# A change to a kernel

A Trainium2 kernel in Tile. Each change is traced through the code before it is run; then its result is given, and at the end why.

## The inputs

From the reference program:

~~~python
D_MODEL = 1024
BATCH = 1
SEQ = 512
DEPTH = 2
N_A_LAYERS = DEPTH // 2
N_B_LAYERS = DEPTH - N_A_LAYERS
HEAD_DIM = 64
MIX_WIDTH = D_MODEL
MEM_HEADS = 4
MEM_WIDTH = MEM_HEADS * HEAD_DIM
N_MEM = 256
LRU_WIDTH = MIX_WIDTH - MEM_WIDTH
LRU_BLOCKS = 6
LRU_BLOCK = LRU_WIDTH // LRU_BLOCKS
CONV_WIDTH = 4
LRU_C = 8.0
SWA_Q_HEADS = (MIX_WIDTH - MEM_WIDTH) // HEAD_DIM
SWA_KV_HEADS = 4
SWA_GROUP = SWA_Q_HEADS // SWA_KV_HEADS
KV_WIDTH = SWA_KV_HEADS * HEAD_DIM
WINDOW = 128
BLOCK = 128
ROPE_DIM = HEAD_DIM // 4
ROPE_THETA = 500000.0
D_FF = -(-8 * D_MODEL // (3 * 256)) * 256
A_IN_WIDTH = 2 * LRU_WIDTH + MEM_WIDTH
B_IN_WIDTH = SWA_Q_HEADS * HEAD_DIM + MEM_WIDTH
EPS = 1e-6
NEG_INF = -1e30
DEPTH_2 = 1
GRID_W = 64
CTX_LEN = 256
D_MIX = D_MODEL
D_MLSTM = D_MIX // 2
MLSTM_HEADS = 4
MLSTM_DH = D_MLSTM // MLSTM_HEADS
QKV_BLOCK = 4
N_QKV_BLOCKS = D_MLSTM // QKV_BLOCK
CONV_K = 3
CHUNK = 128
D_FOURIER = D_MIX - D_MLSTM
FOURIER_GROUPS = 4
N_EXPERT_GROUPS = 4
def setup_inputs(seed=0):
    out = dict(first_inputs(seed))
    for name, value in second_inputs(seed + 1).items():
        if name != "x":
            out[name + "_2"] = value
    return out
def setup_inputs(seed=0):
    import zlib
    import numpy as np
    out = dict(_drawn_inputs(seed))
    spreads = {}
    factors = {'b_gate_r': 4.741,
     'b_gate_i': 3.34,
     'sinks': 3.397,
     'ctx_2': 2.859,
     'b_ada_2': 3.359,
     'g_pre_mix_2': 3.141,
     'g_post_mix_2': 3.848,
     'g_post_ffn_2': 8.0,
     'conv_b_2': 4.97,
     'mlstm_norm_w_2': 7.524,
     'mlstm_skip_2': 8.0,
     'b_router_group_2': 4.276,
     'b_router_expert_2': 8.0}
    for name, (base, spread) in spreads.items():
        noise = np.random.default_rng([zlib.crc32(name.encode()), seed]).standard_normal(out[name].shape)
        drawn = base * np.exp(spread * noise) if base else spread * noise
        out[name] = jnp.asarray(drawn.astype(out[name].dtype))
    for name, factor in factors.items():
        out[name] = (out[name] * factor).astype(out[name].dtype)
    return out
~~~

## The kernel

This version passes the check below. Parts that the changes do not touch are left out, as marked.

~~~python
import math
import numpy as np
import concourse.bass as bass
import concourse.tile as tile
from concourse import mybir
F32 = mybir.dt.float32
F32R = mybir.dt.float32r
I32 = mybir.dt.int32
AF = mybir.ActivationFunctionType
ALU = mybir.AluOpType
AX = mybir.AxisListType
PSUM = bass.MemoryType.PSUM
DRAM = bass.MemoryType.DRAM
P = 128
T = 512
D = 1024
NM = 256
DFF = 2816
EPS = 1e-6
NEG = -1e30
FFN_PARTS = [(0, 8), (8, 7), (15, 7)]
HEAD_ORDER = [0, 3, 1, 4, 2, 5, 6, 9, 7, 10, 8, 11]
Q_PERM = np.concatenate([np.arange(h * 64, h * 64 + 64) for h in HEAD_ORDER])
def _cols(v):
    return np.ascontiguousarray(v.reshape(-1, P).T)
def _feat(x):
    n = x.shape[0]
    return np.ascontiguousarray(x.T.reshape(-1, P, n).transpose(1, 0, 2))
def _wchunks(w, width=256):
    k, m = w.shape
    return np.ascontiguousarray(w.reshape(k // P, P, m // width, width).transpose(2, 1, 0, 3))
VEC = {}
CST = {}
CS1 = {}
CS2 = {}
NE = 16
ORDER_F = [0, 1, 2, 3, 4, 5]
ORDER_B = [1, 0, 5, 4, 3, 2]
def _pack(parts, table):
    at = 0
    out = []
    for name, a in parts:
        table[name] = (at, a.shape[1])
        at += a.shape[1]
        out.append(a)
    return np.ascontiguousarray(np.concatenate(out, 1))
def _consts():
# ... lines 48 to 52 left out
    C = np.ones((P, T), f)
    S = np.zeros((P, T), f)
# ... lines 55 to 77 left out
    def blk(x):
        return x.reshape(4, P, T).transpose(1, 0, 2).reshape(P, 4 * T).astype(f)
# ... lines 80 to 92 left out
def _consts3():
    f = np.float32
    m = np.arange(P)
    lt = (m[:, None] < m[None, :]).astype(f)
    io = np.broadcast_to(np.arange(4, dtype=f), (P, 4))
    eb = np.broadcast_to((np.arange(NE) * T).astype(f), (P, NE))
    return np.ascontiguousarray(np.concatenate([lt, io, eb], 1))
def _sincos():
    f = np.float32
    q = D // 4
    freq = (f(1.0) / (f(10000.0) ** (np.arange(q, dtype=f) / f(q)))).astype(f)
    rows, cols = T // 64, 64
    r = np.arange(rows, dtype=f)[:, None] * freq
    c = np.arange(cols, dtype=f)[:, None] * freq
    er = np.concatenate([np.sin(r), np.cos(r)], -1)
    ec = np.concatenate([np.sin(c), np.cos(c)], -1)
    emb = np.concatenate([np.broadcast_to(er[:, None], (rows, cols, D // 2)),
                          np.broadcast_to(ec[None], (rows, cols, D // 2))], -1)
    return emb.reshape(T, D).astype(f)
def _bdiag(w):
    out = np.zeros((4, P, P), w.dtype)
    w = w.reshape(4, 32, 4, 4)
    for b in range(32):
        out[:, 4 * b:4 * b + 4, 4 * b:4 * b + 4] = w[:, b]
    return np.ascontiguousarray(out.transpose(1, 0, 2))
def prep(i):
# ... lines 119 to 188 left out
    a["b_rt"] = np.ascontiguousarray(np.concatenate([i["b_router_group_2"][0], i["b_router_expert_2"][0]])[None])
    g = i["w_gate_2"][0].reshape(NE, 8, P, T)
    u = i["w_up_2"][0].reshape(NE, 8, P, T)
    a["w_gu"] = np.ascontiguousarray(np.concatenate([g, u], 3).transpose(0, 2, 1, 3))
    a["w_dn"] = np.ascontiguousarray(i["w_down_2"][0].reshape(NE, 4, P, D).transpose(0, 2, 1, 3))
    tab = D + np.arange(NE * T, dtype=np.int32)
    a["tab0"] = np.ascontiguousarray(tab.reshape(NE * T, 1))
    a["dest"] = np.ascontiguousarray(
        (np.arange(T, dtype=np.int32).reshape(4, P).T[:, :, None] * 2 + np.arange(2, dtype=np.int32)).reshape(P, 8))
    return a
class Kern:
    def __init__(self, tc, I, O, tap=None):
        self.tc, self.nc, self.I, self.O = tc, tc.nc, I, O
        self.tapf = tap
        self.fake = None
    def tap(self, name, ap):
        if self.tapf and name in self.O:
            self.nc.sync.dma_start(self.O[name], ap)
    def v(self, name):
        s, n = VEC[name]
        return self.vec[:, s:s + n]
    def c(self, name):
        if name in CST:
            s, n = CST[name]
            return self.cst[:, s:s + n]
        s, n = CS1[name]
        return self.cst1[:, s:s + n]
    def X1(self, shape, dt=F32):
        return self.px.tile([P, *shape], dt, name="X1")
    def split(self, hi, lo, src, scale=None):
        nc = self.nc
        if scale is None:
            nc.scalar.copy(hi, src)
            nc.vector.tensor_sub(lo, src, hi.bitcast(F32))
        else:
            nc.scalar.activation(hi, src, AF.Copy, scale=scale)
            nc.vector.scalar_tensor_tensor(lo, src, scale, hi.bitcast(F32), op0=ALU.mult, op1=ALU.subtract)
    def mm3(self, ps, wh, wl, xh, xl, start, stop):
        mm = self.nc.tensor.matmul
        mm(ps, lhsT=wh, rhs=xh, start=start, stop=False)
        mm(ps, lhsT=wh, rhs=xl, start=False, stop=False)
        mm(ps, lhsT=wl, rhs=xh, start=False, stop=stop)
    def wload(self, src, K, gain=None):
        nc = self.nc
        raw = self.pw.tile([P, K, 256], F32, name="wraw", bufs=self.rawb)
        nc.sync.dma_start(raw, src)
        out = []
        for k0 in range(0, K, 4):
            n = min(4, K - k0)
            hi = self.pw.tile([P, 4, 256], F32R, name="whi", bufs=self.wbufs)
            lo = self.pw.tile([P, 4, 256], F32R, name="wlo", bufs=self.wbufs)
            if gain is None:
                self.split(hi[:, :n], lo[:, :n], raw[:, k0:k0 + n])
            else:
                for k in range(n):
                    self.split(hi[:, k], lo[:, k], raw[:, k0 + k], gain[:, k0 + k:k0 + k + 1])
            out.append((hi, lo))
        return out
    def dense(self, chunks, K, xh, xl, N, evac, first=4, gain=None, order=None):
        M = len(chunks) * 2
# ... lines 249 to 252 left out
        while i < M:
# ... lines 254 to 257 left out
            for m in grp:
                if m // 2 not in loaded:
                    loaded[m // 2] = self.wload(chunks[m // 2], K, gain)
                ps.append(self.pps.tile([P, T], F32, name="mm", bufs=6))
            for k in range(K):
                for m, p in zip(grp, ps):
                    hi, lo = loaded[m // 2][k // 4]
                    o = (m % 2) * P
                    self.mm3(p[:, :N], hi[:, k % 4, o:o + P], lo[:, k % 4, o:o + P], xh[:, k, :N], xl[:, k, :N],
                             k == 0, k == K - 1)
            for m, p in zip(grp, ps):
                evac(m, p[:, :N])
    def rsqrt(self, y, x, w):
        nc = self.nc
        t = self.pt.tile([P, w], I32, name="rs_t", bufs=2)
        a = self.pt.tile([P, w], F32, name="rs_a", bufs=2)
        nc.vector.tensor_scalar(t, x.bitcast(I32), 1, None, op0=ALU.logical_shift_right)
        nc.vector.tensor_scalar(y.bitcast(I32), t, -1.0, 1597463007.0, op0=ALU.mult, op1=ALU.add)
        for _ in range(3):
            nc.vector.tensor_mul(a, y, y)
            nc.vector.scalar_tensor_tensor(a, a, -0.5, x, op0=ALU.mult, op1=ALU.mult)
            nc.vector.scalar_tensor_tensor(y, a, 1.5, y, op0=ALU.add, op1=ALU.mult)
    def rstd_row(self, accs, N, out, dim=D):
        nc = self.nc
        nt = N // P
        ps = self.pps.tile([P, T], F32, name="ax", bufs=2)
# ... lines 284 to 287 left out
        x = self.pt.tile([P, 4], F32, name="rs_x", bufs=2)
        y = self.pt.tile([P, 4], F32, name="rs_y", bufs=2)
        nc.vector.tensor_scalar(x[:, :nt], ps[:, :nt], 1.0 / dim, EPS, op0=ALU.mult, op1=ALU.add)
        self.rsqrt(y[:, :nt], x[:, :nt], nt)
        dg = self.pt.tile([P, 4, P], F32, name="tmp", bufs=self.tb)
        nc.vector.tensor_mul(dg[:, :nt], self.c("ident")[:, None, :].to_broadcast([P, nt, P]),
                             y[:, :nt, None].to_broadcast([P, nt, P]))
        ps2 = self.pps.tile([P, T], F32, name="ax", bufs=2)
        nc.tensor.matmul(ps2[:, :N], lhsT=self.ones, rhs=dg[:, :nt].rearrange("p a b -> p (a b)"), start=True, stop=True)
        nc.scalar.copy(out, ps2[:, :N])
    def tmp(self, n=T):
        t = self.pt.tile([P, T], F32, name="tmp", bufs=self.tb)
        return t[:, :n]
    def sq_acc(self, acc, src, first):
        nc = self.nc
        if first:
            nc.scalar.activation(acc, src, AF.Square)
        else:
            s = self.tmp(acc.shape[-1])
            nc.scalar.activation(s, src, AF.Square)
            nc.gpsimd.tensor_add(acc, acc, s)
    def acc_tile(self, n=T):
        t = self.pt.tile([P, T], F32, name="acc", bufs=2)
        return t[:, :n]
    def row_tile(self, n=T):
        t = self.pt.tile([P, T], F32, name="rrow", bufs=2)
        return t[:, :n]
    def post_norm(self, mix, acc, gain, h, next_gain, last=None):
# ... lines 316 to 319 left out
        if last is None:
            xh = self.p1.tile([P, 8, T], F32R, name="xh")
            xl = self.p1.tile([P, 8, T], F32R, name="xl")
        acc2 = self.acc_tile() if last is None else last
        for c in range(8):
            t = self.tmp()
            nc.vector.scalar_tensor_tensor(t, mix[:, c], gain[:, c:c + 1], rr, op0=ALU.mult, op1=ALU.mult)
            (nc.gpsimd if c % 2 else nc.vector).tensor_add(h[:, c], h[:, c], t)
            if last is None:
                self.split(xh[:, c], xl[:, c], h[:, c], None if next_gain is None else next_gain[:, c:c + 1])
            self.sq_acc(acc2, h[:, c], c == 0)
        if last is not None:
            return acc2
        rr2 = self.row_tile()
        self.rstd_row([acc2], T, rr2)
        return xh, xl, rr2
    def out_proj(self, chunks, yh, yl):
        mix = self.X1([8, T])
        acc = self.acc_tile()
        def evac(m, ps):
            self.sq_acc(acc, ps, m == 0)
            self.nc.vector.tensor_copy(mix[:, m], ps)
        self.dense(chunks, 8, yh, yl, T, evac)
        return mix, acc
    def ffn(self, l, xh, xl, rr):
# ... lines 345 to 348 left out
        for p, (s, n) in enumerate(FFN_PARTS):
            ah = self.p1.tile([P, 8, T], F32R, name="ah")
            al = self.p1.tile([P, 8, T], F32R, name="al")
            gt = {}
            def evac(m, ps):
                j = m // 2
                t = self.tmp()
                if m % 2 == 0:
                    nc.vector.tensor_mul(t, ps, rr)
                    nc.scalar.activation(t, t, AF.Silu)
                    gt[j] = t
                else:
                    nc.vector.tensor_mul(t, ps, rr)
                    (nc.gpsimd if j % 2 else nc.vector).tensor_mul(t, t, gt.pop(j))
                    self.split(ah[:, j], al[:, j], t)
# ... lines 364 to 368 left out
            def evac2(m, ps):
                if p == 0:
                    nc.vector.tensor_copy(mix[:, m], ps)
                else:
                    nc.vector.tensor_add(mix[:, m], mix[:, m], ps)
                if last:
                    self.sq_acc(acc, mix[:, m], m == 0)
            self.dense([self.I[f"w_fo{l}_{p}"][j] for j in range(4)], n, ah, al, T, evac2, first=2)
        return mix, acc
    def mem_kv(self):
# ... lines 379 to 381 left out
        mh = self.p1.tile([P, 8, NM], F32R, name="ah")
        ml = self.p1.tile([P, 8, NM], F32R, name="al")
# ... lines 384 to 390 left out
        for l in range(2):
            mk = self.p1.tile([P, 2, NM], F32, name=f"mk{l}")
            mv = self.p1.tile([P, 2, 256], F32, name=f"mv{l}")
            self.mk.append(mk)
            self.mv.append(mv)
            def evac(m, ps):
                if m < 2:
                    nc.vector.tensor_mul(mk[:, m], ps, rr)
                    return
                t = self.tmp(NM)
                nc.vector.tensor_mul(t, ps, rr)
                pt = self.pps.tile([P, T], F32, name="ax", bufs=2)
                for b in range(2):
                    nc.tensor.transpose(pt[:, b * P:(b + 1) * P], t[:, b * P:(b + 1) * P], self.c("ident"))
                nc.scalar.copy(mv[:, :, (m - 2) * P:(m - 1) * P], pt[:, :256].rearrange("p (b f) -> p b f", b=2))
            self.dense([self.I[f"w_mem{l}"][j] for j in range(2)], 8, mh, ml, NM, evac)
    def pv_evac(self, pls, yh, yl, c):
        for r, ps in enumerate(pls):
            s = slice(64 * r, 64 * r + 64)
            self.nc.scalar.copy(yh[s, c], ps[s])
            self.nc.vector.tensor_sub(yl[s, c], ps[s], yh[s, c].bitcast(F32))
    def mem_attn(self, l, mq, yh, yl):
        nc = self.nc
        mk, mv = self.mk[l], self.mv[l]
        for c in range(2):
            pts = [self.p1.tile([P, 2, T], F32, name="pT", bufs=2) for _ in range(2)]
            for tp in range(2):
                pss = [self.pps.tile([P, 2, NM], F32, name="mm", bufs=6) for _ in range(2)]
# ... lines 419 to 423 left out
                for r in range(2):
                    ps = pss[r]
                    st = self.pt.tile([P, 3, 2], F32, name="at_s", bufs=3)
                    nc.vector.reduce_max(st[:, 0], ps, axis=AX.X)
                    nc.vector.tensor_scalar(st[:, 0], st[:, 0], -0.125, None, op0=ALU.mult)
                    e = self.pt.tile([P, 2, NM], F32, name="tmp", bufs=self.tb)
# ... lines 430 to 433 left out
                    px = self.pps.tile([P, 2, 2, P], F32, name="ax", bufs=2)
# ... lines 435 to 440 left out
            for r in range(2):
                ps = self.pps.tile([P, T], F32, name="mm", bufs=6)
# ... lines 443 to 446 left out
    def log_sigmoid_cols(self, out, x, n):
        nc = self.nc
        t = self.p1.tile([P, 4, n], F32, name="ls")
# ... lines 450 to 462 left out
    def layer_a(self, h):
        nc = self.nc
        I = self.I
        xh = self.p1.tile([P, 8, T], F32R, name="xh")
        xl = self.p1.tile([P, 8, T], F32R, name="xl")
# ... lines 468 to 474 left out
        kv = self.p1.tile([P, 4, T], F32, name="kv")
        wg = kv[:, :3].rearrange("p a (b c) -> p (a b) c", b=4).rearrange("p (a j) c -> p a j c", j=2)
        nc.sync.dma_start(wg, I["w_gate"])
        lam = self.p1.tile([P, 3, 6], F32, name="lam")
# ... lines 479 to 481 left out
        hb = self.p1.tile([P, 2, 6], F32, name="hb")
# ... lines 483 to 486 left out
        sc = self.p1.tile([P, 8, T], F32, name="ah")
        av, vv, zv = {}, {}, {}
        mq = hs[:, 6:8]
        def lru1(c):
# ... lines 491 to 498 left out
            pr = [self.pps.tile([P, T], F32, name="ax", bufs=2) for _ in range(2)]
# ... lines 500 to 513 left out
        def lru2(c):
            z, v, a = zv[c], vv[c], av[c]
            nc.scalar.activation(z, z, AF.Sqrt)
            nc.vector.memset(z[:, 0:1], 1.0)
            nc.vector.scalar_tensor_tensor(v, v, 0.5, z, op0=ALU.mult, op1=ALU.mult)
            nc.vector.tensor_tensor_scan(hs[:, c], a, v, 0.0, op0=ALU.mult, op1=ALU.add)
        xrs = {}
        st = {}
        def evac(m, ps):
# ... lines 523 to 530 left out
            elif m < 8:
                nc.vector.tensor_mul(mq[:, m - 6], ps, rr)
                if m == 7:
                    st["yh"] = self.p1.tile([P, 8, T], F32R, name="ah")
                    st["yl"] = self.p1.tile([P, 8, T], F32R, name="al")
# ... lines 536 to 552 left out
    def rope(self, out, src):
        nc = self.nc
        ps = self.pps.tile([P, T], F32, name="ax", bufs=2)
        nc.tensor.matmul(ps, lhsT=self.c("perm"), rhs=src, start=True, stop=True)
        t = self.tmp()
        nc.vector.tensor_mul(t, ps, self.c("ropes"))
        nc.gpsimd.tensor_mul(out, src, self.c("ropec"))
        nc.gpsimd.tensor_add(out, out, t)
    def layer_b(self, h, xh, xl, rr, acc2):
        nc = self.nc
        I = self.I
        kv = self.p1.tile([P, 4, T], F32, name="kv")
        kT = kv[:, :2]
        vt = kv[:, 2:].rearrange("p a (b c) -> p (a b) c", b=2)
        sk = self.p1.tile([P, 12], F32, name="sk")
        nc.sync.dma_start(sk, I["sinks"].to_broadcast([P, 12]))
        def evac_kv(m, ps):
            t = self.tmp()
            nc.vector.tensor_mul(t, ps, rr)
            if m < 2:
                self.rope(kT[:, m], t)
                return
            pt = self.pps.tile([P, 4, P], F32, name="ax", bufs=2)
            for b in range(4):
                nc.tensor.transpose(pt[:, b], t[:, b * P:(b + 1) * P], self.c("ident"))
            nc.scalar.copy(vt[:, :, (m - 2) * P:(m - 1) * P], pt)
        self.dense([I["w_kv"][j] for j in range(2)], 8, xh, xl, T, evac_kv, gain=self.v("norm_kv"))
        qm = self.X1([8, T])
        yh = self.p1.tile([P, 8, T], F32R, name="ah")
        yl = self.p1.tile([P, 8, T], F32R, name="al")
        def swa(c):
            kc = c // 3
            pls = [self.pps.tile([P, T], F32, name="mm", bufs=6) for _ in range(2)]
            skc = sk[:, 2 * c:2 * c + 2]
            for np_ in range(2):
                pss = [self.pps.tile([P, 2, 256], F32, name="mm", bufs=6) for _ in range(2)]
# ... lines 589 to 595 left out
                for r in range(2):
                    ps = pss[r]
                    e = self.pt.tile([P, 2, 256], F32, name="tmp", bufs=self.tb)
                    st = self.pt.tile([P, 5, 2], F32, name="sw_s", bufs=3)
# ... lines 600 to 614 left out
                    px = self.pps.tile([P, 2, 2, P], F32, name="ax", bufs=2)
                    pT = self.pt.tile([P, 2, 2, P], F32, name="tmp", bufs=self.tb)
# ... lines 617 to 633 left out
        def evac_q(m, ps):
            if m >= 6:
                nc.vector.tensor_mul(qm[:, m], ps, rr)
                if m == 7:
                    self.mem_attn(1, qm[:, 6:8], yh, yl)
                return
            t = self.tmp()
            nc.vector.tensor_mul(t, ps, rr)
            self.rope(qm[:, m], t)
            swa(m)
# ... lines 644 to 649 left out
        for f in range(2):
            po = self.p1.tile([P, 4, T], F32, name="kv")
# ... lines 652 to 656 left out
    def c2(self, name):
        s, n = CS2[name]
        return self.cst2[:, s:s + n]
    def ada_start(self):
        nc = self.nc
        self.sc = self.pt.tile([P, 2, 8], F32, name="silc")
        for j, n in enumerate(("c", "c_ctx")):
            nc.scalar.activation(self.sc[:, j], self.v(n), AF.Silu)
        self.ada_next = 0
    def ada_step(self):
# ... lines 667 to 671 left out
        raw = self.pw.tile([P, 8, 256], F32, name="wraw", bufs=self.rawb)
        nc.sync.dma_start(raw, self.I["w_ada"][j])
        for w in range(2 if j < 8 else 1):
# ... lines 675 to 681 left out
            ps = self.pps.tile([P, T], F32, name="ax", bufs=2)
# ... lines 683 to 687 left out
            else:
                r, o = divmod((j - 8) * 256, D)
                ro = self.pt.tile([1, 3, 256], F32, name="rowt", bufs=1)
# ... lines 691 to 699 left out
    def conv3(self, out, x, n, st):
        nc = self.nc
        for c in range(4):
            y = self.tmp(n)
            nc.scalar.activation(y, x[:, c], AF.Identity, bias=self.v("conv_b_2")[:, c:c + 1],
                                 scale=self.v("conv2_w1")[:, c:c + 1])
            nc.vector.scalar_tensor_tensor(y[:, 1:], x[:, c, :n - 1], self.v("conv2_w0")[:, c:c + 1], y[:, 1:],
                                           op0=ALU.mult, op1=ALU.add)
            nc.vector.scalar_tensor_tensor(y[:, :n - 1], x[:, c, 1:], self.v("conv2_w2")[:, c:c + 1], y[:, :n - 1],
                                           op0=ALU.mult, op1=ALU.add)
            nc.scalar.activation(out[:, c], y, AF.Silu)
    def features(self, xm, act, n, q, k, v, G, c0):
        nc = self.nc
        for w, (src, dst) in enumerate(((act, q), (act, k), (xm, v))):
            for c in range(4):
                ps = self.pps.tile([P, T], F32, name="mm", bufs=6)
                nc.tensor.matmul(ps[:, :n], lhsT=self.wqkv[:, w, c], rhs=src[:, c], start=True, stop=True)
                nc.scalar.copy(dst[:, c], ps[:, :n])
        ps = self.pps.tile([P, T], F32, name="ax", bufs=2)
        for w, src in enumerate((q, k, v)):
# ... lines 720 to 726 left out
        for t in range(n // P):
            for src, dst in ((k, self.ktok), (v, self.vext)):
                px = self.pps.tile([P, 4, P], F32, name="mm", bufs=6)
# ... lines 730 to 732 left out
    def mix_in(self, h, acc):
        nc, tc, I = self.nc, self.tc, self.I
        gs = self.pm.tile([P, 2, 8], F32, name="gs")
        for w in range(2):
            nc.vector.scalar_tensor_tensor(gs[:, w], self.modc[:, w, 8:16], 1.0, self.v("g_pre_mix_2"),
                                           op0=ALU.add, op1=ALU.mult)
        def modulate(dh, dl, src, w, n, rr):
            for c in range(8):
                t = self.tmp(n)
                sh = self.modc[:, w, c:c + 1]
                nc.vector.scalar_tensor_tensor(t, src[:, c], gs[:, w, c:c + 1], rr, op0=ALU.mult, op1=ALU.mult)
                nc.scalar.activation(dh[:, c], t, AF.Identity, bias=sh)
                nc.vector.scalar_tensor_tensor(dl[:, c], t, sh, dh[:, c].bitcast(F32), op0=ALU.add, op1=ALU.subtract)
        with tc.tile_pool(name="pa", bufs=1) as pa, tc.tile_pool(name="pw2", bufs=1) as pw:
            self.pw = pw
            self.wqkv = pa.tile([P, 3, 4, P], F32, name="wqkv")
            nc.sync.dma_start(self.wqkv, I["w_qkv"])
            self.wif = pa.tile([P, 12, P], F32, name="wif")
            nc.sync.dma_start(self.wif, I["w_if"])
            wfo = self.pt.tile([P, 4, P], F32, name="tmp", bufs=self.tb)
            nc.sync.dma_start(wfo, I["w_four"])
            dftc = pa.tile([P, 2, P], F32, name="dftc")
            nc.sync.dma_start(dftc, I["dftc"])
            ab = pa.tile([P, 4, 2, P], F32, name="ab")
            for j in range(2):
                ps = self.pps.tile([P, 4, P], F32, name="mm", bufs=6)
                nc.tensor.matmul(ps, lhsT=dftc[:, j], rhs=wfo, start=True, stop=True)
                nc.scalar.copy(ab[:, :, j], ps)
            NC = 256
# ... lines 762 to 764 left out
            qkv = self.pm.tile([P, 3, 4, NC], F32, name="X2")
            c3 = self.pm.tile([P, 2, 8, NC], F32R, name="X3")
# ... lines 767 to 780 left out
            xl = self.pm.tile([P, 8, T], F32R, name="X2")
            modulate(xh, xl, h, 0, T, rr)
            xu = self.pm.tile([P, 2, 4, T], F32, name="X4")
            xm, u = xu[:, 0], xu[:, 1]
            def evac(m, ps):
                if m < 4:
                    nc.vector.tensor_copy(xm[:, m], ps)
                    if m == 3:
                        self.conv3(self.act, xm, T, None)
                elif m < 8:
                    nc.scalar.activation(self.sz[:, m - 4], ps, AF.Silu)
                else:
                    nc.vector.tensor_copy(u[:, m - 8], ps)
            self.dense([I["w_in2"][j] for j in range(6)], 8, xh, xl, T, evac)
            qk = self.pm.tile([P, 2, 4, T], F32, name="X2")
# ... lines 796 to 799 left out
            for t in range(4):
                for g in range(0, 4, 2):
                    ps = self.pps.tile([P, 2, 256], F32, name="mm", bufs=6)
# ... lines 803 to 806 left out
    def gate_rows(self, pb):
        nc = self.nc
        W = 768
        ig, f = self.G
        a01 = pb.tile([64, W], F32, name="gM")
        nc.sync.dma_start(a01, self.I["a01"][0:64])
        b = pb.tile([64, W], F32, name="gb")
        t = pb.tile([64, W], F32, name="gt")
        t1 = pb.tile([P, W], F32, name="gT1")
        t2 = pb.tile([P, W], F32, name="gT2")
        sm = pb.tile([64, 4, 6], F32, name="gsm")
# ... lines 818 to 824 left out
        M = pb.tile([64, W], F32, name="gM")
# ... lines 826 to 828 left out
        F, B = slice(0, 32), slice(32, 64)
# ... lines 830 to 853 left out
        dg = pb.tile([64, 8, 6], F32, name="gdg")
        nc.vector.tensor_mul(dg, self.c2("rowsel")[0:64, :, None].to_broadcast([64, 8, 6]),
                             dc[:, None, :].to_broadcast([64, 8, 6]))
        ps = self.pps.tile([P, T], F32, name="ax", bufs=2)
        nc.tensor.matmul(ps[:, :48], lhsT=self.ones[0:64], rhs=dg.rearrange("p a b -> p (a b)"), start=True, stop=True)
        self.decay = self.pk.tile([P, 8, 6], F32, name="decay")
        nc.vector.tensor_copy(self.decay, ps[:, :48].rearrange("p (a b) -> p a b", b=6))
        self.colt = self.pk.tile([P, 6, 2, P], F32, name="colt")
        for ch in range(6):
            px = self.pps.tile([P, 2, P], F32, name="ax", bufs=2)
# ... lines 864 to 866 left out
        self.mh = self.pk.tile([64, T], F32R, name="mh")
        self.ml = self.pk.tile([64, T], F32R, name="mlo")
# ... lines 869 to 871 left out
        self.selr = self.pk.tile([64, 8, P], F32R, name="selr")
        for j in range(2):
            ss = self.pt.tile([P, 4, P], F32, name="tmp", bufs=self.tb)
            nc.sync.dma_start(ss[0:64], self.I["sel"][0:64, 4 * j:4 * j + 4])
            nc.scalar.copy(self.selr[:, 4 * j:4 * j + 4], ss[0:64])
    def col(self, ch, kind, d, h):
        r = 64 * (kind % 2) + 32 * d + h
        return self.colt[:, ch, kind // 2, r:r + 1]
    def mlstm(self, pb):
        nc = self.nc
        scale = P ** -0.5
        for h in range(4):
            hout = pb.tile([P, 4, P], F32, name="hout", bufs=2)
            s_ps = self.pps.tile([P, 4, P], F32, name="mm", bufs=6)
# ... lines 886 to 888 left out
            s_sb = pb.tile([P, 4, P], F32, name="ssb", bufs=2)
            nc.scalar.activation(s_sb, s_ps, AF.Copy, scale=scale)
            for d in range(2):
                r = 4 * d + h
                order = (ORDER_F, ORDER_B)[d]
                kw = pb.tile([P, 5, P], F32, name="kw", bufs=2)
                C = pb.tile([P, 5, 132], F32, name="C", bufs=2)
                for j in range(5):
                    ch = order[j]
                    nc.vector.tensor_scalar(kw[:, j], self.ktok[:, ch, h], self.col(ch, 1, d, h), None, op0=ALU.mult)
                    cps = self.pps.tile([P, T], F32, name="mm", bufs=6)
# ... lines 900 to 906 left out
                mps = self.pps.tile([P, 4, P], F32, name="ax", bufs=2)
                nc.tensor.matmul(mps, lhsT=self.selr[:, r], rhs=self.mh, start=True, stop=False)
                nc.tensor.matmul(mps, lhsT=self.selr[:, r], rhs=self.ml, start=False, stop=True)
                dd = pb.tile([P, 4, P], F32, name="dd", bufs=2)
# ... lines 911 to 916 left out
                for ch in range(4):
                    pos = order.index(2 + ch) - 1
                    p1 = self.pps.tile([P, 2, 256], F32, name="mm", bufs=6)
# ... lines 920 to 922 left out
                    nm = pb.tile([P, 132], F32, name="nm", bufs=3)
# ... lines 924 to 935 left out
            mv = pb.tile([P, 4, 2], F32, name="lnmv", bufs=2)
            rs = pb.tile([P, 4], F32, name="lnr", bufs=2)
            for ch in range(4):
                bs = pb.tile([P, 6], F32, name="lnbs", bufs=2)
                nc.vector.bn_stats(bs, hout[:, ch])
                nc.vector.bn_aggr(mv[:, ch], bs)
            va = pb.tile([P, 4], F32, name="lnva", bufs=2)
            nc.vector.tensor_scalar(va, mv[:, :, 1], EPS, None, op0=ALU.add)
            self.rsqrt(rs, va, 4)
            hps = self.pps.tile([P, T], F32, name="ax", bufs=2)
# ... lines 946 to 954 left out
    def fourier(self):
        nc = self.nc
        ct = self.c2("ct").rearrange("p (a b) -> p a b", b=T)
        st = self.c2("st").rearrange("p (a b) -> p a b", b=T)
        for g in range(4):
            ps = self.pps.tile([P, T], F32, name="mm", bufs=6)
            for t in range(4):
                for j, m in enumerate((ct, st)):
                    nc.tensor.matmul(ps, lhsT=self.pq[:, t, g, j * P:(j + 1) * P], rhs=m[:, t], start=t + j == 0,
                                     stop=t + j == 4)
            self.split(self.yh[:, 4 + g], self.yl[:, 4 + g], ps)
    def row_bcast(self, out, r):
        self.nc.sync.dma_start(out, self.modr[r:r + 1].to_broadcast([P, D]))
    def cols_rstd(self, out, ssq, n=4):
        nc = self.nc
        x = self.pt.tile([P, 4], F32, name="rs_x", bufs=2)
        nc.vector.tensor_scalar(x, ssq, 1.0 / D, EPS, op0=ALU.mult, op1=ALU.add)
        self.rsqrt(out, x, 4)
    def mix_out(self, h):
        nc, tc, I = self.nc, self.tc, self.I
        with tc.tile_pool(name="pc", bufs=1) as pc:
            rows = pc.tile([P, 3, D], F32, name="rows")
# ... lines 977 to 979 left out
            for t in range(4):
                for f in range(2):
                    px = self.pps.tile([P, 4, P], F32, name="mm", bufs=6)
# ... lines 983 to 985 left out
            y = self.pm.tile([P, 4, D], F32, name="X2")
            ssq = pc.tile([P, 3, 4], F32, name="ssq")
            for f in range(2):
                ps = [self.pps.tile([P, T], F32, name="mm", bufs=6) for _ in range(4)]
                for kk in range(2):
                    raw = pc.tile([P, 4, T], F32, name="wraw2", bufs=2)
                    nc.sync.dma_start(raw, I["w_out2"][f, kk])
                    for k in range(4):
                        hi = pc.tile([P, T], F32R, name="whi2", bufs=6)
                        lo = pc.tile([P, T], F32R, name="wlo2", bufs=6)
                        self.split(hi, lo, raw[:, k])
                        kc = 4 * kk + k
                        for t in range(4):
                            s = slice(t * P, (t + 1) * P)
                            self.mm3(ps[t], self.yh[:, kc, s], self.yl[:, kc, s], hi, lo, kc == 0, kc == 7)
                for t in range(4):
                    nc.vector.tensor_copy(y[:, t, f * T:(f + 1) * T], ps[t])
# ... lines 1003 to 1005 left out
            rs = pc.tile([P, 2, 4], F32, name="rs")
# ... lines 1007 to 1013 left out
            hT = pc.tile([P, 8, T], F32, name="hT")
            for t in range(4):
# ... lines 1016 to 1019 left out
                for f in range(2):
                    px = self.pps.tile([P, 4, P], F32, name="mm", bufs=6)
                    for c in range(4):
                        o = (4 * f + c) * P
                        nc.tensor.transpose(px[:, c], y[:, t, o:o + P], self.c("ident"))
                    nc.scalar.copy(hT[:, 4 * f:4 * f + 4, t * P:(t + 1) * P], px)
            self.tap("h2", y)
            wr = pc.tile([P, 8, 20], F32, name="wr")
            nc.sync.dma_start(wr, I["w_rt"])
            br = pc.tile([P, 20], F32, name="br")
            nc.sync.dma_start(br, I["b_rt"].to_broadcast([P, 20]))
            lps = self.pps.tile([P, 4, 20], F32, name="ax", bufs=2)
# ... lines 1032 to 1034 left out
            lg = pc.tile([P, 4, 20], F32, name="lg")
            nc.vector.tensor_add(lg, lps, br[:, None].to_broadcast([P, 4, 20]))
            self.route(pc, lg)
    def route(self, pc, lg):
        nc = self.nc
        g, e = lg[:, :, 0:4], lg[:, :, 4:20].rearrange("p t (g j) -> p t g j", j=4)
        c3 = pc.tile([P, P + 20], F32, name="c3")
        nc.sync.dma_start(c3, self.I["cst3"])
        lt, io, eb = c3[:, :P], c3[:, P:P + 4], c3[:, P + 4:]
        dest = self.pm2.tile([P, 8], I32, name="dest")
# ... lines 1045 to 1047 left out
        def t4(*sh):
            n[0] += 1
            return pc.tile([P, *sh], F32, name=f"rt{n[0]}")
        def b4(x):
            return x[:, :, None].to_broadcast([P, 4, 4])
        def first_max(x):
            mx, oh, ix = t4(4), t4(4, 4), t4(4)
            nc.vector.reduce_max(mx, x, axis=AX.X)
            nc.vector.tensor_tensor(oh, x, b4(mx), op=ALU.is_equal)
            nc.vector.scalar_tensor_tensor(oh, oh, -100.0, io_b, op0=ALU.mult, op1=ALU.add)
            nc.vector.tensor_reduce(ix, oh, axis=AX.X, op=ALU.min)
            nc.vector.tensor_tensor(oh, oh, b4(ix), op=ALU.is_equal)
            return mx, oh
# ... lines 1061 to 1081 left out
        A = [t4(4, 16), t4(4, 16)]
# ... lines 1083 to 1087 left out
        AA = t4(4, 16)
        nc.vector.tensor_add(AA, A[0], A[1])
        rp = self.pps.tile([P, 5, 16], F32, name="ax", bufs=2)
        for t in range(4):
            for u in range(t):
                nc.tensor.matmul(rp[:, t], lhsT=self.ones, rhs=AA[:, u], start=u == 0, stop=False)
            nc.tensor.matmul(rp[:, t], lhsT=lt, rhs=AA[:, t], start=t == 0, stop=True)
        for t in range(4):
            nc.tensor.matmul(rp[:, 4], lhsT=self.ones, rhs=AA[:, t], start=t == 0, stop=t == 3)
# ... lines 1097 to 1099 left out
        pos, posi = t4(4, 2), self.pm2.tile([P, 4, 2], I32, name="posi")
# ... lines 1101 to 1114 left out
        ti = pc.tile([64, P], I32, name="ti")
        nc.sync.dma_start(ti, self.tab.rearrange("(r s) o -> r (s o)", s=P))
        tf = pc.tile([64, P], F32, name="tf")
        nc.vector.tensor_copy(tf, ti)
        tp = self.pps.tile([P, 64], F32, name="ax", bufs=2)
# ... lines 1120 to 1123 left out
    def moe(self, O):
        nc, tc, I = self.nc, self.tc, self.I
        with tc.tile_pool(name="pe", bufs=1) as pe:
            cnts = [nc.values_load(self.cnt[0:1, e:e + 1], min_val=0, max_val=T) for e in range(NE)]
            def gather(i):
                xg = pe.tile([P, D], F32, name="xg", bufs=2)
                nc.gpsimd.indirect_dma_start(out=xg, out_offset=None, in_=self.h2d[:],
                                             in_offset=bass.IndirectOffsetOnAxis(ap=self.srci[:, i:i + 1], axis=0))
                return xg
            def scatter(i, yo):
                nc.gpsimd.indirect_dma_start(out=self.yd[:],
                                             out_offset=bass.IndirectOffsetOnAxis(ap=self.dsti[:, i:i + 1], axis=0),
                                             in_=yo, in_offset=None)
            def transposed(src, n, split):
                out = []
                for f in range(n // 4):
                    px = self.pps.tile([P, 4, P], F32, name="ax", bufs=2)
                    for c in range(4):
                        o = (4 * f + c) * P
                        nc.tensor.transpose(px[:, c], src[:, o:o + P], self.c("ident"))
                    hi = pe.tile([P, 4, P], F32R if split else F32, name="tph" if split else "tpf", bufs=5 if split else 3)
                    if split:
                        lo = pe.tile([P, 4, P], F32R, name="tpl", bufs=5)
                        self.split(hi, lo, px)
                        out.append((hi, lo))
                    else:
                        nc.scalar.copy(hi, px)
                        out.append((hi, None))
                return out
            def block(i, xt, gu, dn, fast, between=None):
                ps = [self.pps.tile([P, T], F32, name="mm", bufs=6) for _ in range(2)]
                for k in range(8):
                    hi, lo = xt[k // 4]
                    w = gu(k)
                    for j in range(2):
                        s = slice(j * T, (j + 1) * T)
                        if fast:
                            self.mm3(ps[j], hi[:, k % 4], lo[:, k % 4], w[0][:, s], w[1][:, s], k == 0, k == 7)
                        else:
                            nc.tensor.matmul(ps[j], lhsT=hi[:, k % 4], rhs=w[:, s], start=k == 0, stop=k == 7)
                a = pe.tile([P, T], F32, name="a", bufs=2)
                nc.scalar.activation(a, ps[0], AF.Silu)
                nc.vector.tensor_mul(a, a, ps[1])
                if between:
                    between()
                (at,) = transposed(a, 4, fast)
                yo = pe.tile([P, D], F32, name="yo", bufs=2)
                ps = [self.pps.tile([P, T], F32, name="mm", bufs=6) for _ in range(2)]
                for k in range(4):
                    w = dn(k)
                    for j in range(2):
                        s = slice(j * T, (j + 1) * T)
                        if fast:
                            self.mm3(ps[j], at[0][:, k], at[1][:, k], w[0][:, s], w[1][:, s], k == 0, k == 3)
                        else:
                            nc.tensor.matmul(ps[j], lhsT=at[0][:, k], rhs=w[:, s], start=k == 0, stop=k == 3)
                nc.scalar.copy(yo[:, :T], ps[0])
                nc.vector.tensor_copy(yo[:, T:], ps[1])
                scatter(i, yo)
            raws, cache, xts = {}, {}, {}
            def loads(e):
                rg = pe.tile([P, 8, D], F32, name="rg", bufs=2)
                rd = pe.tile([P, 4, D], F32, name="rd", bufs=2)
                for k in range(0, 8, 2):
                    nc.sync.dma_start(rg[:, k:k + 2], I["w_gu"][e][:, k:k + 2])
                for k in range(0, 4, 2):
                    nc.sync.dma_start(rd[:, k:k + 2], I["w_dn"][e][:, k:k + 2])
                raws[e] = (rg, rd)
            def piece(e, which, k):
                if (e, which, k) not in cache:
                    hi = pe.tile([P, D], F32R, name="ehi", bufs=4)
                    lo = pe.tile([P, D], F32R, name="elo", bufs=4)
                    self.split(hi, lo, raws[e][which][:, k])
                    cache[e, which, k] = (hi, lo)
                return cache[e, which, k]
            def rest(e, b):
                with tc.If(cnts[e] > b * P):
                    rg, rd = raws[e]
                    xt = transposed(gather(4 * e + b), 8, False)
                    block(4 * e + b, xt, lambda k: rg[:, k], lambda k: rd[:, k], False)
                    if b < 3:
                        rest(e, b + 1)
            loads(0)
            xts[0] = transposed(gather(0), 8, True)
            for e in range(NE):
                nxt = e + 1 < NE
                if nxt:
                    loads(e + 1)
                    xg = gather(4 * (e + 1))
                def between():
                    if nxt:
                        xts[e + 1] = transposed(xg, 8, True)
                block(4 * e, xts[e], lambda k: piece(e, 0, k), lambda k: piece(e, 1, k), True, between)
                if nxt:
                    for k in range(2):
                        piece(e + 1, 0, k)
                rest(e, 1)
        with tc.tile_pool(name="pf", bufs=1) as pf:
            row = pf.tile([P, D], F32, name="row")
            self.row_bcast(row, 3)
            ssq = pf.tile([P, 4], F32, name="ssq")
            rs = pf.tile([P, 4], F32, name="rs")
            ys = []
            for t in range(4):
                yi = pf.tile([P, 2, D], F32, name="yi", bufs=4)
# ... lines 1229 to 1240 left out
    def second(self, h, acc):
        nc, tc, I = self.nc, self.tc, self.I
        with tc.tile_pool(name="pq", bufs=1) as pq:
            self.pq_ = pq
            self.G = [pq.tile([64, 768], F32, name=f"G{j}") for j in range(2)]
            self.ktok = pq.tile([P, 6, 4, P], F32, name="ktok")
            self.vext = pq.tile([P, 6, 4, 129], F32, name="vext")
            nc.vector.memset(self.vext[:, :, :, P:P + 1], 1.0)
            self.act = pq.tile([P, 4, T], F32, name="act")
            self.sz = pq.tile([P, 4, T], F32, name="sz")
# ... lines 1251 to 1257 left out
            self.yh = self.pm.tile([P, 8, T], F32R, name="X3")
            self.yl = self.pm.tile([P, 8, T], F32R, name="X4")
            n2 = sum(n for _, n in CS2.values())
            with tc.tile_pool(name="pk", bufs=1) as pk:
                self.pk = pk
                self.cst2 = pk.tile([P, n2], F32, name="cst2")
                nc.sync.dma_start(self.cst2, I["cst2"])
                with tc.tile_pool(name="pg", bufs=1) as pg:
                    self.gate_rows(pg)
                with tc.tile_pool(name="pb", bufs=1) as pb:
                    self.wis = pb.tile([P, 4, 8], F32, name="wis")
# ... lines 1269 to 1279 left out
    def run(self):
# ... lines 1281 to 1284 left out
        with tc.tile_pool(name="p0", bufs=1) as p0, tc.tile_pool(name="pm2", bufs=1) as pm2, \
                tc.tile_pool(name="px", bufs=1) as px, \
                tc.tile_pool(name="pd", bufs=1, space=DRAM) as pd, \
                tc.tile_pool(name="pps", bufs=1, space=PSUM) as pps:
# ... lines 1289 to 1291 left out
            self.vec = p0.tile([P, nv], F32, name="vec")
            nc.sync.dma_start(self.vec, self.I["vec"])
            self.ones = p0.tile([P, P], F32, name="ones")
            nc.vector.memset(self.ones, 1.0)
            self.cst = p0.tile([P, ncst], F32, name="cst")
            self.modc = p0.tile([P, 2, 16], F32, name="modc")
            acc2 = p0.tile([P, T], F32, name="acc2")
            self.wk = pm2.tile([P, 2, 4], F32, name="wk")
            self.cnt = pm2.tile([1, 16], I32, name="cnt")
            self.dsti = pm2.tile([P, 64], I32, name="dsti")
            self.srci = pm2.tile([P, 64], I32, name="srci")
            self.tab = pd.tile([NE * T, 1], I32, name="tab")
            self.h2d = pd.tile([T, D], F32, name="h2d")
            self.yd = pd.tile([D + NE * T, D], F32, name="yd")
            self.modr = pd.tile([4, D], F32, name="modr")
            with tc.tile_pool(name="ph", bufs=1) as ph:
                h = ph.tile([P, 8, T], F32, name="h")
                with tc.tile_pool(name="pt1", bufs=1) as pt, tc.tile_pool(name="p1", bufs=1) as p1, \
                        tc.tile_pool(name="pw", bufs=1) as pw:
                    self.pt, self.p1, self.pw = pt, p1, pw
                    if self.fake is None:
# ... lines 1313 to 1317 left out
                        self.cst1 = p1.tile([P, n1], F32, name="cst1")
# ... lines 1319 to 1323 left out
                        self.tap("hB2", h)
                    else:
                        nc.sync.dma_start(h, self.I["fake"])
                        nc.sync.dma_start(self.cst, self.I["cst"])
# ... lines 1328 to 1339 left out
                with tc.tile_pool(name="pt2", bufs=1) as pt, tc.tile_pool(name="pm", bufs=1) as pm:
                    self.pt, self.pm = pt, pm
                    self.second(h, acc)
            with tc.tile_pool(name="pt3", bufs=1) as pt:
                self.pt = pt
                self.moe(self.O["out"])
def kernel(**inputs):
    import concourse.bacc as bacc
    from concourse.bass_utils import run_bass_kernel_spmd
    arrays = prep({k: np.asarray(v) for k, v in inputs.items()})
    nc = bacc.Bacc("TRN2", target_bir_lowering=False, num_devices=1)
    I = {k: nc.dram_tensor(k + "_in", a.shape, mybir.dt.from_np(a.dtype), kind="ExternalInput").ap()
         for k, a in arrays.items()}
    out = nc.dram_tensor("out_0", (T, D), F32, kind="ExternalOutput").ap()
    with tile.TileContext(nc) as tc:
        Kern(tc, I, {"out": out}).run()
    r = run_bass_kernel_spmd(nc, [{k + "_in": a for k, a in arrays.items()}], core_ids=[0])
    return r.results[0]["out_0"].reshape(1, T, D)
~~~

## The check

Each version is built for the chip and then run in the instruction-level simulator with its race detector on. The run must end, and the outputs must be finite and agree with the reference within bounds. A version can fail by a data race, a semaphore race, a deadlock, NaN or inf, wrong values, a read of memory that it has not written, or a refusal by the build. The simulator fills memory that was never written with NaN and refuses most reads of bytes that still belong to an earlier tile. Tile gives a tile its slot at its first write; tiles of one tag take their slots in the order in which the code first writes them, while other ready work may be reordered; a deadlock over slots is found when the kernel is built.

## Change 1, to the kernel above

~~~diff
--- before.py
+++ after.py
@@ -1126,7 +1126,7 @@
         with tc.tile_pool(name="pe", bufs=1) as pe:
             cnts = [nc.values_load(self.cnt[0:1, e:e + 1], min_val=0, max_val=T) for e in range(NE)]
             def gather(i):
-                xg = pe.tile([P, D], F32, name="xg", bufs=2)
+                xg = pe.tile([P, D], F32, name="xg", bufs=3)
                 nc.gpsimd.indirect_dma_start(out=xg, out_offset=None, in_=self.h2d[:],
                                              in_offset=bass.IndirectOffsetOnAxis(ap=self.srci[:, i:i + 1], axis=0))
                 return xg
@@ -1203,16 +1203,18 @@
                     block(4 * e + b, xt, lambda k: rg[:, k], lambda k: rd[:, k], False)
                     if b < 3:
                         rest(e, b + 1)
+            xgs = {0: gather(0), 1: gather(4)}
             loads(0)
-            xts[0] = transposed(gather(0), 8, True)
+            xts[0] = transposed(xgs[0], 8, True)
             for e in range(NE):
                 nxt = e + 1 < NE
+                if e + 2 < NE:
+                    xgs[e + 2] = gather(4 * (e + 2))
                 if nxt:
                     loads(e + 1)
-                    xg = gather(4 * (e + 1))
                 def between():
                     if nxt:
-                        xts[e + 1] = transposed(xg, 8, True)
+                        xts[e + 1] = transposed(xgs[e + 1], 8, True)
                 block(4 * e, xts[e], lambda k: piece(e, 0, k), lambda k: piece(e, 1, k), True, between)
                 if nxt:
                     for k in range(2):
~~~

### Trace

1. Hunks in order.
   - Tag `xg` in pool `pe` goes from `bufs=2` to `bufs=3`: one more [128, 1024] F32 slot, 4096 bytes per partition.
   - Before `loads(0)`, `xgs = {0: gather(0), 1: gather(4)}` is new, and `xts[0]` now reads `xgs[0]`.
   - In the expert loop, `gather(4 * (e + 1))` gives way to `xgs[e + 2] = gather(4 * (e + 2))` under `e + 2 < NE`, placed ahead of `loads(e + 1)`.
   - `between` reads `xgs[e + 1]` instead of the local `xg`. PSUM tags and explicit semaphores are untouched.

2. Indices. Trip e=0 gathers column 8 into `xgs[2]`, and `between` transposes `xgs[1]`, column 4, which is expert 1. Trip e=7 gathers column 36 for expert 9 and transposes `xgs[8]`, gathered at e=6 from column 32. Trip e=13 gathers column 60 for expert 15. Trip e=14 gathers nothing and reads `xgs[15]`. Trip e=15 has `nxt` false. Every key is written before it is read, and the highest column, 60, lies inside `srci` [P, 64]. The closure over `e` is safe because `block` calls `between()` in the same trip.

3. Who writes the bytes the early gathers read? `self.srci` and `self.h2d` must be filled before `moe`; their writers are in left-out lines. Column 0 was gathered at this point already, and column 4 soon after. Tile tracks the read-after-write dependencies on both, so moving a gather earlier does not detach it from its producer. The columns gathered are the same set as before, so no new row index appears. Nothing in the `moe` loop writes `h2d`; its scatters go to `self.yd`.

4. Straight-line slots of `xg`. Call the slots s0, s1, s2: `xgs[0]` in s0, `xgs[1]` in s1, and at e=0 `xgs[2]` in s2. `xts[0] = transposed(xgs[0], 8, True)` is traced before trip 0 and frees s0; `between` at e=0 frees s1. Entering trip 1, only `xgs[2]` must stay alive, so `xgs[3]` has room. The peak without the conditionals is two.

5. The conditionals need more care: does `rest(e, 1)` starve with `xgs[e + 2]` held? Its reader is in `between` of trip e+1, after the `If`. At rest(0, 1), s2 is held and s0 and s1 are free. b=1 gathers column 1 into s0, b=2 column 2 into s1, b=3 column 3 needs a third tile.
   A strict rotation would give b=3 slot s2, whose release comes after the `If`: a cycle. Tile however allocates from a free pool. The b=1 tile is fully read by `xt = transposed(gather(4 * e + b), 8, False)` before the nested `rest(e, b + 1)`, so s0 is free again for b=3.

6. Checking that against the old count: with `bufs=2`, `xg` for e+1 was consumed by `between` before `rest`, so two slots were free for three nested gathers. Now three slots less one held are again two. The same reuse of the b=1 slot at b=3 is needed, with no extra demand. A release in first-in-first-out order is not required by a free pool.

7. Does the held gather race with the conditional work? The gather of e+2 is issued from GpSimd, and may still be landing while `rest(e, 1)` issues other gathers and scatters. The Trainium skill's DMA page says that two DMAs on one engine are unordered and only the full completion semaphore orders them. Its destination slot is distinct from those used inside the `If`, and the transposes in trip e+1 wait on its own completion, which Tile generates. Slot reuse by `xgs[e + 3]` carries waits on earlier readers too.

8. Space in `pe`, bytes per partition: xg 12288, tph 10240, tpl 10240, tpf 6144, a 4096, yo 8192, rg 65536, rd 32768, ehi 16384, elo 16384, total 182272. `X1` in the still-open `px` adds 16384, giving 198656; `acc2`, `ones` and `modc` add 2688, giving 201344. The Trainium skill's SBUF page puts the usable size at about 208 KiB, 212992. Some 11 KB remain for `vec`, `cst`, the small `pm2` tiles and `pt3`. The widths of `vec` and `cst` are set in left-out lines, so this total cannot be finished; growth is 4096 bytes.

9. Operand legality is unchanged: each gather still writes SBUF from DRAM on GpSimd, with the same shapes, and TensorE still transposes F32 with `ident`.

10. Weighing. The riskiest access is the `xgs[e + 2]` tile held across `rest`; it is covered by the third slot together with the b=1 tile's last read inside `transposed` before the nested call. The leftover doubts are a rotating allocation and the unseen widths in SBUF. The forecast is that the version passes.

Verdict before the run: it passes the check (chance of passing: 80 in 100).

### Result

The version deadlocked.

~~~text
DeadlockException: Deadlock detected!
Tile ehi_11887 (needed by I-11889, InstTensorCopy from kernel.py::221) is waiting for a slot of tag 'ehi' (without tag= or offset=, a tile's tag is its name) of pool 'pe' (bufs=4); all of that tag's slots are held by ehi_11644, ehi_11648, ehi_11867, ehi_11877.
Tile xg_11653 (needed by I-11652, BassTileConditionalBlock from kernel.py::1200) is waiting for a slot of tag 'xg' (without tag= or offset=, a tile's tag is its name) of pool 'pe' (bufs=3); only 1 of that tag's slots is held (by xg_11472), but this control-flow block can't start until as many are free as its body uses.
Tile rg_11845 (needed by I-11847, InstDMACopy from kernel.py::1188) is waiting for a slot of tag 'rg' (without tag= or offset=, a tile's tag is its name) of pool 'pe' (bufs=2); all of that tag's slots are held by rg_11446, rg_11476.
Tile rd_11846 (needed by I-11851, InstDMACopy from kernel.py::1190) is waiting for a slot of tag 'rd' (without tag= or offset=, a tile's tag is its name) of pool 'pe' (bufs=2); all of that tag's slots are held by rd_11447, rd_11477.
If the tiles on a line above must be live at the same time, raise bufs= for their tag or give some of them another tag.
  line 1356, in kernel: with tile.TileContext(nc) as tc:
~~~

## Trying a fix

The `xg` line names the conditional block of `rest`, kernel.py::1200. Its nested bodies gather three tiles, b=1, 2, 3, all tagged `xg`. The block starts only when as many slots are free as its body uses. At `bufs=3` one slot is held, xg_11472, so two are free; three tiles over three slots evidently count as three. The held tile is likely `xgs[e + 2]`, read in `between` of the next trip, behind the block. The `rg`, `rd` and `ehi` lines likely follow: their holders await the block or the next expert's matmuls. The change set this off by carrying `xgs[e + 2]` across `rest` under the tag the body uses. A repair must supply slots for the body that no prefetch holds. A separate tag does so without a fourth 4096-byte slot.

~~~diff
--- before.py
+++ after.py
@@ -1126,6 +1126,6 @@
         with tc.tile_pool(name="pe", bufs=1) as pe:
             cnts = [nc.values_load(self.cnt[0:1, e:e + 1], min_val=0, max_val=T) for e in range(NE)]
-            def gather(i):
-                xg = pe.tile([P, D], F32, name="xg", bufs=3)
+            def gather(i, name="xg", bufs=2):
+                xg = pe.tile([P, D], F32, name=name, bufs=bufs)
                 nc.gpsimd.indirect_dma_start(out=xg, out_offset=None, in_=self.h2d[:],
                                              in_offset=bass.IndirectOffsetOnAxis(ap=self.srci[:, i:i + 1], axis=0))
@@ -1200,5 +1200,5 @@
                 with tc.If(cnts[e] > b * P):
                     rg, rd = raws[e]
-                    xt = transposed(gather(4 * e + b), 8, False)
+                    xt = transposed(gather(4 * e + b, "xr", 1), 8, False)
                     block(4 * e + b, xt, lambda k: rg[:, k], lambda k: rd[:, k], False)
                     if b < 3:
~~~

The block now asks for one `xr` slot, which nothing outside `rest` holds; each nested gather follows the last read of the previous one. Prefetches need two `xg` slots: `xgs[e + 2]` takes the slot of `xgs[e]`, whose transposes precede it, while `xgs[e + 1]` lives. Space stays at 8192 + 4096 = 12288 bytes. The risks are the unseen widths of `vec` and `cst`, and a nested block entered with a single `xr` slot. Both look small. Chance of passing: 88 in 100.

The patched version passed the check.

The run confirms that the block starts once its gathers have their own tag, that one `xr` slot serves three nested gathers, and that two `xg` slots carry the two-ahead prefetch; the patched version was not run on a chip. The patch cures the fault. It gives up the third `xg` slot of the change and the second slot that the conditional gathers had before it, so each waits for the previous one's transposes.

## Why change 1 failed

The deciding rule is the message's: the block "can't start until as many are free as its body uses". Before the change `between` had drained the tile for `e + 1` ahead of `rest(e, 1)`, so both slots were free. After it the tile's reader stood behind the block; its transposes need `ax` slots and likely queue behind the body's own tiles, which closes the cycle (the message does not name that tag).

On a chip. The build stops while the instructions are being ordered, so no program exists and nothing reaches a chip.

The trace in hindsight. Step 5 went wrong: "The b=1 tile is fully read ... so s0 is free again for b=3." It asked the right question, and reuse within the body is real: the patched version runs three nested gathers on one `xr` slot. But the step took that reuse to lower what the block asks for at its start. Tile schedules everything inside an `If` as a discrete unit, so the demand is settled before the block starts.

Step 6, "with no extra demand", repeats the error. With `bufs=2` the body could ask for at most two. Raising `bufs` to 3 evidently raised the demand to three while one slot stayed held.

Step 10's claim that the held tile "is covered by the third slot" rests on step 5 and falls with it. Its doubt about a "rotating allocation" is not the mechanism reported. Step 7 examined a race in a block that never starts. The byte sum of step 8 recounts to 182272 and stands, unfinished as it said.

To carry over. When a prefetch is moved so that its tile stays live across a Tile `If`, and that tile's reader follows the block, compare the free slots of the tag with all the tiles that the body, nested blocks included, first writes under it (capped at the tag's `bufs`, as the passing versions with three gathers on two slots and on one suggest), not with its peak liveness.
